# A change to a kernel

A Trainium2 kernel in raw Bass. Each change is traced through the code before it is run; then its result is given, and at the end why.

## The inputs

From the reference program:

~~~python
D_MODEL = 1024
BATCH = 1
SEQ = 512
DEPTH = 2
N_MIXERS = 2
N_A_LAYERS = (DEPTH + 1) // 2
N_B_LAYERS = DEPTH // 2
RMS_EPS = 1e-6
NEG_INF = -1e30
A_GROUPS = ((128, 1), (512, 4), (2048, 16))
A_N_GROUPS = len(A_GROUPS)
A_HEADS = 16
A_HEAD_DIM = D_MODEL // A_HEADS
A_WIDTH = A_HEADS * A_HEAD_DIM
A_IN_WIDTH = A_N_GROUPS * 3 * A_WIDTH
ROPE_THETA = 10000.0
B_HEADS = 4
B_KEY_DIM = D_MODEL // 2 // B_HEADS
B_VAL_DIM = D_MODEL // B_HEADS
B_QK_WIDTH = B_HEADS * B_KEY_DIM
B_V_WIDTH = B_HEADS * B_VAL_DIM
B_GATE_RANK = 16
B_GATE_TAU = 16.0
B_CHUNK = 64
B_IN_WIDTH = 2 * B_QK_WIDTH + 2 * B_V_WIDTH + 2 * B_GATE_RANK
FFN_HIDDEN = -(-8 * D_MODEL // (3 * 256)) * 256
MIX_WIDTH = D_MODEL
N_HEADS = 8
QK_NOPE_DIM = 64
QK_ROPE_DIM = 32
V_HEAD_DIM = 64
Q_LORA_RANK = 384
KV_LORA_RANK = 256
ATTN_WIDTH = N_HEADS * V_HEAD_DIM
Q_BLOCK = 128
CONV_WIDTH = MIX_WIDTH - ATTN_WIDTH
CONV_GROUPS = 8
CONV_K = 3
PROJ_WIDTH = sum(PROJ_SPLITS)
D_FF = 2816
N_MOD = 9
def setup_inputs(seed=0):
    out = dict(first_inputs(seed))
    for name, value in second_inputs(seed + 1).items():
        if name != "x":
            out[name + "_2"] = value
    return out
def setup_inputs(seed=0):
    import zlib
    import numpy as np
    out = dict(_drawn_inputs(seed))
    spreads = {}
    factors = {'a_q_norm': 8.0,
     'a_k_norm': 8.0,
     'b_gate_bias_f': 2.941,
     'b_gate_bias_b': 2.733,
     'b_out_norm': 4.473,
     'q_a_norm_2': 4.09,
     'ffn2_norm_2': 3.193,
     'ffn1_norm_2': 3.742,
     'attn_out_norm_2': 2.996,
     'conv_out_norm_2': 2.797}
    for name, (base, spread) in spreads.items():
        noise = np.random.default_rng([zlib.crc32(name.encode()), seed]).standard_normal(out[name].shape)
        drawn = base * np.exp(spread * noise) if base else spread * noise
        out[name] = __import__('jax').numpy.asarray(drawn.astype(out[name].dtype))
    for name, factor in factors.items():
        out[name] = (out[name] * factor).astype(out[name].dtype)
    return out
~~~

## The kernel

This version passes the check below. Parts that the changes do not touch are left out, as marked.

~~~python
from contextlib import ExitStack, contextmanager
import concourse.bass as bass
from concourse import mybir
F32 = mybir.dt.float32
F32R = mybir.dt.float32r
U8 = mybir.dt.uint8
BF16 = mybir.dt.bfloat16
I32 = mybir.dt.int32
ACT = mybir.ActivationFunctionType
ALU = mybir.AluOpType
ds = bass.ds
AxisListType = mybir.AxisListType
P = 128
T = 512
D = 1024
KT = D // P
FT = 22
PARTS = ((0, 8), (8, 7), (15, 7))
RING = 3
# ... lines 20 to 31 left out
def weight_tiles_of(m):
    u, r = divmod(m, 4)
# ... lines 34 to 38 left out
    GLA_TILES += [("q", _h), ("k", _h), ("v", 2 * _h), ("v", 2 * _h + 1)]
GLA_TILES += [("r", _j) for _j in range(8)]
GLA_FIRST = {"q": 0, "k": 4, "v": 8, "r": 16}
# ... lines 42 to 65 stand in the diff
    for name, n in (("attn_norm", 16), ("ffn_norm", 16), ("a_gain", 12), ("b_out_norm", 8), ("b_bias", 8),
                    ("final_norm", 8), ("c", 8), ("rope2", 4), ("b_ada", 144), ("layer", 98)):
        PC[name] = at
# ... lines 69 to 73 left out
class TilePos:
    def __init__(self):
        self.n = 0
        self.p = 0
        self.uses = [0, 0, 0]
        self.loops = []
    def count(self, k):
        c = self.n + k
        for var, per, _ in self.loops:
            c = c + var * per
        return c
    def free(self, a):
        i = self.n + a
        return self.count(a + 1 if i >= RING else a + RING - i)
    def slot(self, a=0):
# ... lines 89 to 95 stand in the diff
    def step(self):
        self.uses[self.slot()] += 1
        self.n += 1
        self.p += 1
# ... lines 100 to 114 left out
def tile_loop(eng, pos, iters, per, uses=None, chain=None, links=0):
    start, marks, before = pos.n, chain.n if chain else 0, list(pos.uses)
    uses = uses or (per // RING,) * RING
# ... lines 118 to 129 left out
    pos.n = start + per * iters
    pos.uses = [b + u * iters for b, u in zip(before, uses)]
class NormSems:
    def __init__(self, sem, name, kt):
        self.kt = kt
# ... lines 135 to 145 left out
class Norm:
    def __init__(self, sems, first=0, every=1, set=0):
        self.first, self.every, self.set, self.kt = first, every, set, sems.kt
# ... lines 149 to 154 left out
def program(nc, A, out):
    ctx = ExitStack()
    with ctx:
# ... lines 158 to 172 left out
        SBUF_END = nc.sbuf_top
# ... lines 174 to 196 left out
        ident = fixed("ident", [P, P])
# ... lines 198 to 224 left out
        early = Region(qk1_at, qk1_at + 2 * 6 * T * 4)
# ... lines 226 to 231 left out
        beside = Region(norm_at, norm_end)
# ... lines 233 to 274 left out
        blk2 = Region(shared_at, SBUF_END)
        cq_hi = blk2("cq_hi", [P, 3, T], F32R)
        cq_lo = blk2("cq_lo", [P, 3, T], F32R)
        ckv_hi = blk2("ckv_hi", [P, 2, T], F32R)
        ckv_lo = blk2("ckv_lo", [P, 2, T], F32R)
        q2 = blk2("q2", [P, 2, T])
# ... lines 281 to 287 stand in the diff
        gain2 = blk2("gain2", [P, T])
        nmax2 = blk2("nmax2", [P, 4])
        lsum2 = blk2("lsum2", [P, 2, 4])
        linv2 = blk2("linv2", [P, 4])
        qscale = blk2("qscale", [P, 4])
        ss2 = blk2("ss2", [P, 8])
        norm2 = blk2("norm2", [P, 4, 4])
        blk2.at = max(blk2.at, ffn1st.at)
        gs = blk2("gs", [P, 2, 3, 8])
        shift = blk2("shift", [P, 2, 3, 8])
        gate = blk2("gate", [P, 2, 3, 8])
        rope2 = blk2("rope2", [P, T])
        mask2 = blk2("mask2", [P, T])
        acc2 = blk2("acc2", [P, T])
        o_at = blk2.at
        o_tok = blk2("o_tok", [P, 4, T])
        once = Region(o_at, blk2.at)
# ... lines 305 to 307 left out
        k_early = Region(a_at_byte, a_at_byte + KT * T * 4)("k_early", [P, 4, T])
        conv = Region(a_at_byte + (KT + 4) * T * 4, a_at_byte + 2 * KT * T * 4)("conv", [P, 4, T])
        def k_of(h):
            return k_early[:, h, :] if h < 4 else k_late[:, h - 4, :]
        psP = ctx.enter_context(nc.psum_tensor("psP", [P, RING, T], F32))
        psS = ctx.enter_context(nc.psum_tensor("psS", [P, 2, 2 * T], F32))
# ... lines 314 to 318 left out
        evac_done = sem("evac_done")
# ... lines 320 to 335 left out
        N_co = Norm(NormSems(sem, "conv", 4))
# ... lines 337 to 367 left out
        gain_turned, gain_ready, kpe_ready, key_scale_ready, qscale_ready, q2_ready = (
            sem(n) for n in ("gain_turned", "gain_ready", "kpe_ready", "key_scale_ready", "qscale_ready", "q2_ready"))
        scores2, masked2, exp2_done, turned2, probT2_ready, pv2_done, o2_ready = (
# ... lines 371 to 376 stand in the diff
            return par[:, PC[name] + i:PC[name] + i + n]
        def lc(l, name, i=0, n=1):
            return pc("layer", l * LAYER_COLS + LC[name] + i, n)
        h_split = (lambda kt: h_hi[:, kt, :]), (lambda kt: h_lo[:, kt, :])
        a_split = (lambda kt: a_hi[:, kt, :]), (lambda kt: a_lo[:, kt, :])
        cq_split = (lambda kt: cq_hi[:, kt, :]), (lambda kt: cq_lo[:, kt, :])
# ... lines 383 to 385 left out
        def _(sp):
            pos = TilePos()
            def load(src, cols=D):
                sp.wait_ge(lo_done, pos.free(0))
                sp.dma_start(raw[:, pos.slot(), 0:cols], src).then_inc(landed[pos.slot()], 16)
                pos.step()
            def load_many(src, count, cols=D):
                if count >= RING:
                    with tile_loop(sp, pos, count // RING, RING) as it:
# ... lines 395 to 400 left out
            def block2_consts():
                sp.wait_ge(N_ffn1.acc_ready, N_ffn1.turns(0) + 1)
                sp.dma_start(mask2[:, :], A["mask2"]).then_inc(blk2_in, 16)
                sp.dma_start(posn[:, :], A["positions"].broadcast_to((P, T))).then_inc(blk2_in, 16)
# ... lines 405 to 422 left out
            sp.dma_start(ident[:, :], A["ident"]).then_inc(consts_in, 16)
# ... lines 424 to 465 left out
            for l in range(2):
# ... lines 467 to 469 left out
                for (kind, k), cols in zip(MIXER[6:], MIXER_COLS[6:]):
                    if kind == "q":
                        load(one(A["uq"], l * 8 + k), cols)
                    elif kind in "KV":
                        if k == 0:
                            s = pos.slot()
                            dst = raw[:, s, :].rearrange("p (k h c) -> p k h c", k=2, h=8)
                            src = A["ukv"][8 * l:8 * l + 8].rearrange("h p (k c) -> k p h c", k=2)
                            half = slice(0, 64) if kind == "K" else slice(64, P)
                            sp.wait_ge(lo_done, pos.free(0))
                            for kt in range(2):
                                sp.dma_start(dst[:, kt, :, :], src[kt, :, :, half]).then_inc(landed[s], 16)
                        pos.step()
                    else:
                        load(one(A["mix_in"], l * 17 + (5 + 3 * k + ("gate_c", "value", "gate_b").index(kind))))
# ... lines 485 to 491 left out
        def _(pool):
# ... lines 493 to 495 left out
            for F in (F0, F1):
                pool.wait_ge(F.norm.acc_ready, F.norm.turns(0) + 1)
# ... lines 498 to 503 stand in the diff
            chain = Chain(act, scalar_chain)
            copy = ACT.Copy
            def hi(a, cols):
                act.wait_ge(landed[pos.slot(a)], pos.landed(a))
                act.wait_ge(tile_done, pos.free(a))
                s = pos.slot(a)
                nc.scalar.activation(w_hi[:, s, 0:cols], raw[:, s, 0:cols], copy).then_inc(hi_done, 1)
            def evac(func=copy, m=P, **kw):
                act.wait_ge(tile_done, pos.count(RING + 1))
                act.wait_ge(y_used, pos.free(0))
                s = pos.slot()
                nc.scalar.activation(ybuf[0:m, s, :], psP[0:m, s, :], func, **kw).then_inc(evac_done, 1)
                pos.step()
            def project(gate_col=None):
# ... lines 518 to 525 stand in the diff
                elif gate_col is None:
                    evac()
                else:
                    evac(scale=gate_col(m))
# ... lines 530 to 532 left out
            def norm(N, l, dst, sh=None, only_std=False, only_hi=False):
# ... lines 534 to 537 left out
                for m in range(N.kt):
                    act.wait_ge(N.t_ready, N.turns(l) * N.kt + (m + 1))
                    if sh is None:
                        i = nc.scalar.activation(dst(m), tb[:, m % 2, :], copy)
# ... lines 542 to 572 left out
            nc.scalar.activation(spare[:, :], pc("c", 0, 8), copy).then_inc(evac_done, RING)
            def qkv_high(n):
# ... lines 575 to 586 left out
                nc.scalar.activation(by_kt(qkv_hi(n)), by_tile(raw[:, s, :]), copy).then_inc(hi_done, 1)
# ... lines 588 to 593 left out
            def phases_of(k):
                kts = slice(4 * k, 4 * k + 4)
                dst = a_hi[:, kts, :].rearrange("p k (r q) -> p k r q", r=4)
                src = h_hi[:, kts, :].bitcast(F32)
# ... lines 598 to 604 left out
            def first_values(m):
                act.wait_ge(tile_done, RING + m + 1)
                e, j = divmod(m, 4)
                nc.scalar.activation(v0[:, 4 * e:4 * e + 4, j, :], psP[:, m % RING, :].rearrange("p (t c) -> p t c", t=4), copy)\
                    .then_inc(evac_done, 1)
# ... lines 610 to 636 left out
            def copied(n):
                act.wait_ge(turned1, n + 1)
                nc.scalar.activation(probT1[:, n % 2, :], psS[:, 1, 0:T], copy).then_inc(probT1_ready, 1)
# ... lines 640 to 644 left out
            def mixed(p):
                act.wait_ge(pv1_done, p * 4 + 4)
                act.wait_ge(mix_ready, p + 1)
                nc.scalar.activation(o1[:, :].rearrange("p (q r) -> p r q", r=4),
                                     psM[:, :].rearrange("p (r q) -> p r q", r=4), copy).then_inc(o1_ready, 1)
# ... lines 650 to 704 left out
            def keys_turned(h, d):
                act.wait_ge(ket_done, h * 2 + (d + 1))
                nc.scalar.activation(ket[:, d, :, :], gla_banks[1].rearrange("p (b c) -> p b c", c=P), copy).then_inc(ket_ready, 1)
            def output(h, b):
                act.wait_ge(og_done, h * 4 + (b + 1))
                nc.scalar.activation(og[:, h, b, :], gla_banks[b % 2][:, 0:256], copy).then_inc(og_ready, 1)
# ... lines 711 to 754 left out
            for l in range(2):
# ... lines 756 to 760 left out
                first = pos.n
                def prep(k, early=0):
                    cols = MIXER_COLS[k]
                    if not cols:
                        return
                    kind = MIXER[k][0] if k < len(MIXER) else "wo"
                    lands[k % RING] += 2 if kind in "KV" else 1
                    s = pos.slot(first + k - pos.n)
                    act.wait_ge(landed[s], 16 * lands[k % RING])
                    act.wait_ge(tile_done, first + k + 1 - early)
                    nc.scalar.activation(w_hi[:, s, 0:cols], raw[:, s, 0:cols], copy).then_inc(hi_done, 4 if kind in "KV" else 1)
# ... lines 772 to 775 left out
                def split(m):
                    N, dst, k, name = (N_cq, cq_hi, m, "q_a") if m < 3 else (N_ckv, ckv_hi, m - 3, "kv_a")
                    act.wait_ge(evac_done, pos.count(RING))
                    nc.scalar.activation(dst[:, k, :], ybuf[:, pos.slot(-1), :], copy, scale=lc(l, name, k)).then_inc(N.hi_ready, 1)
                for m in range(5):
# ... lines 781 to 785 left out
                    if m == 3:
                        act.wait_ge(gain_turned, l + 1)
                        nc.scalar.activation(gain2[:, :], psS[:, 0, T:2 * T], copy).then_inc(gain_ready, 1)
                rstd_by_log(N_cq)
                rstd_by_log(N_ckv)
                evac(m=64)
                evac()
                prep(K_STEP, early=3)
                def values(b):
                    if b == 0:
                        act.wait_ge(N_ckv.rstd_ready, N_ckv.turns(l) + 1)
                    act.wait_ge(tile_done, pos.count(RING + 1))
                    nc.scalar.activation(v_all[:, b, :], psP[:, pos.slot(), :], copy, scale=small[:, 1, 2, b:b + 1]).then_inc(evac_done, 1)
                    pos.step()
                values(0)
# ... lines 801 to 828 stand in the diff
                    act.wait_ge(ovar_ready, l * 4 + i + 1)
                    chain.link(nc.scalar.activation(norm2[:, i, 1:2], norm2[:, i, 0:1], ACT.Ln))
                    nc.scalar.activation(norm2[:, i, 2:3], norm2[:, i, 1:2], ACT.Exp, scale=-0.5).then_inc(ostd_ready, 1)
                def attn_hi(i):
                    act.wait_ge(ao_turned, l * 4 + i + 1)
                    nc.scalar.activation(a_hi[:, 0:4, i * P:(i + 1) * P], psS[:, i % 2, 0:T].rearrange("p (k c) -> p k c", k=4), copy)\
                        .then_inc(ao_hi, 1)
                def conv_hi(m):
                    act.wait_ge(N_co.t_ready, N_co.turns(l) * 4 + (m + 1))
                    nc.scalar.activation(a_hi[:, 4 + m, :], tb[:, m % 2, :], copy).then_inc(N_co.hi_ready, 1)
# ... lines 839 to 864 stand in the diff
                for a, s in enumerate(lands):
                    pos.uses[(pos.p + a - len(MIXER)) % RING] = s - 1
                project(lambda m: gate[:, l, 1, m:m + 1])
                norm(N_f2, l, h_split[0], lambda m: shift[:, l, 2, m:m + 1])
# ... lines 869 to 871 left out
        def _(pe):
            pos = TilePos()
            def slot_ready(a=0):
                pe.wait_ge(lo_done, pos.count(RING + 1 + a))
                pe.wait_ge(evac_done, pos.free(a))
            def highs(rhs, n, kt, s):
                hi, lo = w_hi[:, s, kt * P:kt * P + P], w_lo[:, s, kt * P:kt * P + P]
                nc.tensor.matmul(psP[:, s, :], hi, rhs[0](kt), start=(n == 0), stop=False)
                nc.tensor.matmul(psP[:, s, :], lo, rhs[0](kt), start=False, stop=False)
            def lows(K, rhs, n, kt, s):
                mm = nc.tensor.matmul(psP[:, s, :], w_hi[:, s, kt * P:kt * P + P], rhs[1](kt), start=False, stop=(n == K - 1))
                if n == K - 1:
                    mm.then_inc(tile_done, 1)
# ... lines 885 to 887 left out
            def tile(K, rhs, before=None, beside=None):
                slot_ready()
                for kt in range(K):
                    if before:
                        before(kt)
                    for work in (beside or {}).get(kt, ()):
                        work()
                    highs(rhs, kt, kt, pos.slot())
                    lows(K, rhs, kt, kt, pos.slot())
                for work in (beside or {}).get(K, ()):
                    work()
                pos.step()
            def tiles(count, K, rhs, before=None):
# ... lines 901 to 923 left out
            def stats(N, l, src, dst):
                pe.wait_ge(N.acc_ready, N.turns(l) + 1)
                token_sums(src, dst).then_inc(N.stat_ready, 1)
            def spread(N, l, dst):
                pe.wait_ge(N.rstd_ready, N.turns(l) + 1)
                for b in range(4):
                    mm = nc.tensor.transpose(dst[:, b * P:(b + 1) * P],
                                             small[:, N.set, 2, b:b + 1].broadcast_to((P, P)), ident[:, :])
                mm.then_inc(N.bc_ready, 1)
# ... lines 933 to 953 left out
            def ffn(F, l):
                for n, (f0, nf) in enumerate(PARTS):
                    if n == 0:
                        two_tiles(KT, h_split, h_wait(F.norm, l))
# ... lines 958 to 961 left out
                    if F.ada is None:
                        tiles(KT, nf, a_split, before=a_wait)
                    else:
                        g = (F.ada * len(PARTS) + n) * 2
                        for m in range(KT):
                            beside = {}
                            if m == 1:
                                beside = {k: [lambda k=k: ada_sums(g, 2 * k - 2, 2 * k)] for k in range(1, 7)}
                            elif m == KT - 1:
                                beside = {k: [lambda k=k: ada_sums(g + 1, 2 * k - 2, 2 * k)] for k in range(1, 7)}
                            tile(nf, a_split, before=a_wait if m == 0 else None, beside=beside)
            pe.wait_ge(consts_in, 32)
            pe.wait_ge(vector_chain, 1)
            nc.tensor.matmul(psP[:, 0, 0:1], ident[:, :], ones[:, 0:1], start=True, stop=True).then_inc(tile_done, RING)
# ... lines 976 to 983 left out
            def token_tile(m, src, steps=None):
                u, r = divmod(m, 4)
                pe.wait_ge(evac_done, pos.free(0))
# ... lines 987 to 995 left out
            def token_highs(m, src, kt):
# ... lines 997 to 999 left out
                hi, lo = weights_at(m, kt)
# ... lines 1001 to 1003 left out
            def token_lows(m, src, kt):
                r = m % 4
                hi, _ = weights_at(m, kt)
# ... lines 1007 to 1029 left out
            def scores(g):
                p, r = divmod(g, 4)
                s_at = p % 2
                pe.wait_ge(qk1_ready, 8 * p + 4 + r + 1)
                if g:
                    pe.wait_ge(masked1, 2 * g)
                for n in (1, 2):
                    q_at, k_at = (2, 3) if n == 1 else (4, 5)
                    for o in (0, 64):
                        nc.tensor.matmul(psS[:, 0, 8 * o + P * (n + 1):8 * o + P * (n + 2)],
                                         qk1[o:o + 64, s_at, q_at, r * P:(r + 1) * P],
                                         qk1[o:o + 64, s_at, k_at, r * P:(r + 1) * P], start=True, stop=True)
                for j in range(4):
                    a, e = max(0, 64 - P * j), min(256, T + 64 - P * j)
                    for o in (0, 64):
                        mm = nc.tensor.matmul(psS[32 * j:32 * j + 32, 0, 8 * o + a:8 * o + e],
                                              qk1[o:o + 64, s_at, 1, r * P + 32 * j:r * P + 32 * j + 32],
                                              qk1[o:o + 64, s_at, 0, P * j - 64 + a:P * j - 64 + e], start=True, stop=True)
                        if j == 3:
                            mm.then_inc(scores1, 1)
            def turn(n):
                pe.wait_ge(prob1_ready, n + 1)
                if n:
                    pe.wait_ge(probT1_ready, n)
                for j in range(4):
                    mm = nc.tensor.transpose(psS[:, 1, j * P:(j + 1) * P], prob1[n % 2][:, j * P:(j + 1) * P], ident[:, :])
                mm.then_inc(turned1, 1)
            def weigh(g):
# ... lines 1058 to 1078 left out
            pe.wait_ge(evac_done, pos.free(0))
            pe.wait_ge(evac_done, pos.free(1))
# ... lines 1081 to 1089 left out
            for m in range(2, TOKEN_TILES):
                steps = {k: [] for k in range(KT)}
# ... lines 1092 to 1108 left out
            units = iter([(kt, a) for kt in range(KT - 1) for a in range(2)] + [(kt, 2) for kt in range(4)])
# ... lines 1110 to 1143 left out
            def evacuated(i):
                pe.wait_ge(evac_done, RING + first_tile + i + 1)
# ... lines 1146 to 1189 left out
            def out_block(h, b):
# ... lines 1191 to 1194 left out
                steps = [(slice(0, P), attng[:, b * P:(b + 1) * P], vh[:, h % 2, b, :])]
# ... lines 1196 to 1205 left out
            def turn_out(j):
                pe.wait_ge(on_ready, j // 2 + 1)
                if j == 0:
                    consumed(V_TILE[7])
                elif j == 1:
                    pe.wait_ge(logit_ready, 8)
                else:
                    pe.wait_ge(gmix_ready, j)
                dst, e = (turned_v, psM)[j % 2], j % 2
                for b in range(4):
                    mm = nc.tensor.transpose(dst[:, b * P:(b + 1) * P], og[:, j // 2, b, e * P:(e + 1) * P], ident[:, :])
                mm.then_inc(ot_done, 1)
            two_tiles(KT, h_split, h_wait(N_gla, 0))
            for i in range(2, 25):
                g, at = divmod(i - 1, 4)
                h = g - 1
                steps = {k: [] for k in range(KT + 1)}
# ... lines 1223 to 1251 left out
            for l in range(2):
# ... lines 1253 to 1255 left out
                first = pos.n
                two_tiles(KT, h_split, h_wait(N_mix, l))
# ... lines 1258 to 1266 left out
                def consumed2(k):
                    pe.wait_ge(y_used, RING + first + k + 1)
# ... lines 1269 to 1273 left out
                def keys(s, j):
                    slot_ready()
                    for kt in range(2):
                        c = slice(kt * T + j * P, kt * T + (j + 1) * P)
                        nc.tensor.matmul(psP[:, pos.slot(), :], w_hi[:, s, c], ckv_hi[:, kt, :], start=(kt == 0), stop=False)
                        nc.tensor.matmul(psP[:, pos.slot(), :], w_lo[:, s, c], ckv_hi[:, kt, :], start=False, stop=False)
                        mm = nc.tensor.matmul(psP[:, pos.slot(), :], w_hi[:, s, c], ckv_lo[:, kt, :], start=False, stop=(kt == 1))
                    mm.then_inc(tile_done, 1)
                    pos.step()
                def values(s, b):
# ... lines 1284 to 1291 left out
                    pos.step()
                def scores(n):
                    h, i = divmod(n, 4)
# ... lines 1295 to 1306 stand in the diff
                        pe.wait_ge(probT2_ready, l * 32 + n)
# ... lines 1308 to 1314 stand in the diff
                    pe.wait_ge(probT2_ready, l * 32 + n + 1)
                    if i == 0 or h == 7:
                        pe.wait_ge(o2_ready, l * 11 + h + (i if h == 7 else 0))
                    if n == 0:
                        pe.wait_ge(N_cq.var_ready, N_cq.turns(l) + 1)
                    for j in range(i + 1):
                        mm = nc.tensor.matmul(psM[:, i * 64:(i + 1) * 64], probT2[:, n % 2, j * P:(j + 1) * P],
                                              v_all[:, j, h * 64:(h + 1) * 64], start=(j == 0), stop=(j == i))
                    mm.then_inc(pv2_done, 1)
                def turn_out(i):
                    pe.wait_ge(on2_ready, l * 4 + i + 1)
                    if i < 2:
                        pe.wait_ge(masked2, l * 32 + 31 + i)
                    else:
                        pe.wait_ge(ao_ready, l * 4 + i - 1)
                    for k in range(4):
                        mm = nc.tensor.transpose(psS[:, i % 2, k * P:(k + 1) * P], on2[:, k * P:(k + 1) * P], ident[:, :])
                    mm.then_inc(ao_turned, 1)
# ... lines 1333 to 1335 left out
                spread(N_ckv, l, psS[:, 1, T:2 * T])
                values(s, 2)
                values(s, 3)
# ... lines 1339 to 1370 stand in the diff
                    for kt in range(4):
                        highs(a_split, kt, kt, pos.slot(a))
                    if a == 0:
# ... lines 1374 to 1382 stand in the diff
                    pe.wait_ge(N_co.h_ready, N_co.turns(l) * 4 + kt - 3)
                    lows(KT, a_split, kt, kt, pos.slot(a))
                for kt in (4, 5):
# ... lines 1386 to 1390 left out
                for a in range(3):
                    pos.step()
                tiles(KT - 3, KT, a_split)
# ... lines 1394 to 1397 left out
        def _(dve):
# ... lines 1399 to 1401 left out
            def lo_of(a, cols):
                dve.wait_ge(hi_done, pos.count(a + 1))
                s = pos.slot(a)
                v.tensor_tensor(w_lo[:, s, 0:cols], raw[:, s, 0:cols], w_hi[:, s, 0:cols].bitcast(F32), ALU.subtract)\
                    .then_inc(lo_done, 1)
            def y(m=P):
                dve.wait_ge(evac_done, pos.count(RING + 1))
                return ybuf[0:m, pos.slot(), :]
            def used(ins, n=1, wait=True):
                ins.then_inc(y_used, n)
                pos.step()
                if wait:
                    dve.wait_ge(y_used, pos.count(RING))
# ... lines 1415 to 1458 left out
            def scaled(N, l, src, g, dst, sh=None, bc=None):
                dve.wait_ge(N.bc_ready, N.turns(l) + 1)
                def rest(m):
                    dve.wait_ge(N.hi_ready, N.turns(l) * N.kt + (m + 1))
                    hi, low = dst[0](m).bitcast(F32), dst[1](m)
# ... lines 1464 to 1483 left out
            def residual(m, N=None, gate_col=None):
                if N is not None and m == KT - 1:
                    used(v.memset(spare[:, 7:8], 0.0), wait=False)
                    dve.wait_ge(tile_done, pos.count(RING))
                    src = psP[:, pos.slot(-1), :]
# ... lines 1489 to 1492 left out
                    i.then_inc(evac_done, 1)
                    dve.wait_ge(evac_done, pos.count(RING))
# ... lines 1495 to 1499 left out
            def gated(slot_of_a, F, before, ahead):
# ... lines 1501 to 1507 left out
                hi, low = slot_of_a
                chain.link(v.tensor_copy(hi, prod[:, :]))
                v.tensor_tensor(low, prod[:, :], hi.bitcast(F32), ALU.subtract).then_inc(F.a_ready, 1)
# ... lines 1511 to 1600 left out
            var, _, _, aux = smalls(0)
# ... lines 1602 to 1611 left out
            def phases_of(k):
                kts = slice(4 * k, 4 * k + 4)
                dst = a_lo[:, kts, :].rearrange("p k (r q) -> p k r q", r=4)
                src = h_lo[:, kts, :].bitcast(F32)
# ... lines 1616 to 1622 left out
            def tables():
                dve.wait_ge(tables_copied, 1)
                for k in range(12):
                    src, dst = ((cos_t, cosg), (sin_t, sing))[k % 2]
# ... lines 1627 to 1637 left out
            def rotate(m, first):
                i = (m - 8) % 8
                r, tiles, at = i % 4, 4 if i < 4 else 2, 0 if i < 4 else 4
# ... lines 1641 to 1650 left out
                else:
                    v.tensor_tensor(shaped(rot2[:, 0:n], tiles), shaped(bank, tiles)[:, :, :, ::-1, :], table(sing, r, at, tiles),
                                    ALU.mult).then_inc(evac_done, 1)
                    dve.wait_ge(evac_done, RING + m + 1)
# ... lines 1655 to 1664 left out
            def masked(n):
                dve.wait_ge(scores1, n + 1)
                if n >= 2:
                    dve.wait_ge(turned1, n - 1)
                u = n % 8
                stand(u)
                v.tensor_tensor_reduce(prob1[u % 2][:, :], psS[:, 0, T * (u % 2):T * (u % 2) + T], mask1[:, u // 2, :], -0.125, BIG,
                                       ALU.add, ALU.min, nmax1[:, u:u + 1]).then_inc(masked1, 1)
# ... lines 1673 to 1682 left out
            for m in range(TOKEN_TILES + 1):
                k = m - 1
                g, odd = divmod(m - 15, 2)
                turned, sees = g >= 0 and odd, g >= 0 and not odd and g < 29
# ... lines 1687 to 1713 left out
            for g in range(29, 32):
                masked(2 * g)
                masked(2 * g + 1)
                normalised(2 * g)
                normalised(2 * g + 1)
            mixed(7)
            def project(N, gate_col=None, back=False):
# ... lines 1721 to 1728 stand in the diff
            ffn(F0, 0, N_gla, (D, D, D))
            norm(N_gla, 0, lambda m: pc("attn_norm", KT + m))
            mods_of(5)
            def masks_of_gla():
                dve.wait_ge(gla_in, 48)
                v.memset(attng, 0.0)
                for d in range(2):
                    chain.link(v.tensor_copy(pick[:, d, :].rearrange("p (b c) -> p b c", c=P),
                                             pairs[:, d, :].rearrange("p (b c) -> p b c", b=1).broadcast_to((P, 4, P))))
# ... lines 1738 to 1743 left out
            def gate_sums(c):
# ... lines 1745 to 1749 left out
                turn = slice(None, None, -1) if c % 2 else slice(None)
# ... lines 1751 to 1795 left out
            def normed(h):
                dve.wait_ge(gstd_ready, h + 1)
                var, _, inv, aux = smalls(0)
# ... lines 1799 to 1803 left out
            def gated_out(j):
# ... lines 1805 to 1809 left out
                hi, low = a_at(j)
                chain.link(v.tensor_copy(hi, om))
                v.tensor_tensor(low, om, hi.bitcast(F32), ALU.subtract).then_inc(gmix_ready, 1)
# ... lines 1813 to 1877 left out
            for l in range(2):
# ... lines 1879 to 1884 left out
                first = pos.n
                def prep(k):
                    cols = MIXER_COLS[k]
                    if not cols:
                        return
                    kind = MIXER[k][0] if k < len(MIXER) else "wo"
                    wide = 4 if kind in "KV" else 1
                    s = pos.slot(first + k - pos.n)
                    dve.wait_ge(hi_done, first + k + wide)
                    v.tensor_tensor(w_lo[:, s, 0:cols], raw[:, s, 0:cols], w_hi[:, s, 0:cols].bitcast(F32), ALU.subtract)\
                        .then_inc(lo_done, wide)
                for m in range(5):
                    N, hi, lo, k, into, name = (N_cq, cq_hi, cq_lo, m, acc, "q_a") if m < 3 else (N_ckv, ckv_hi, ckv_lo, m - 3, acc2, "kv_a")
# ... lines 1898 to 1902 left out
                def rstd_by_log(N):
                    dve.wait_ge(N.std_ready, N.turns(l) + 1)
                    var, _, inv, aux = smalls(N.set)
# ... lines 1906 to 1916 left out
                v.tensor_tensor(k_early[64:96, 0, :], pe2[0:32, :], prod[0:32, :], ALU.add).then_inc(kpe_ready, 1)
                rstd_by_log(N_ckv)
                def query(h):
                    yq, q = y(), q2[:, h % 2, :]
                    if h >= 2:
                        dve.wait_ge(scores2, l * 32 + 4 * h - 4)
                    chain.mark(v.tensor_tensor(pe2[64:96, :], yq[64:96, :], rope2[64:96, :], ALU.mult))
                    chain.mark(v.tensor_tensor(prod[64:96, :], yq[96:128, :], rope2[96:128, :], ALU.mult))
                    used(v.tensor_copy(q[0:64, :], yq[0:64, :]))
                    chain.sync()
                    v.tensor_tensor(q[64:96, :], pe2[64:96, :], prod[64:96, :], ALU.add).then_inc(q2_ready, 1)
# ... lines 1928 to 1937 stand in the diff
                    bank = psP[:, pos.slot(), :]
                    v.tensor_tensor(k_of(2 * j)[0:64, :], bank[0:64, :], key_scale[0:64, :], ALU.mult)
                    v.tensor_tensor(k_of(2 * j + 1)[0:64, :], bank[64:P, :], key_scale[64:P, :], ALU.mult).then_inc(evac_done, 1)
                    pos.step()
                def gate_c():
                    pos.step()
# ... lines 1944 to 1951 left out
                def gate_b(i):
                    used(v.tensor_tensor(conv[:, i, :], tb[:, 1, :], y(), ALU.mult))
                    squares(N_co, i, conv[:, i, :], acc)
# ... lines 1955 to 1973 stand in the diff
                            gate_c()
                        elif kind == "value":
                            value(k)
                        else:
                            gate_b(k)
                        prep(pos.n - first + 2)
                def output(h, tiles):
                    i = tiles.stop - 1
                    dve.wait_ge(pv2_done, l * 32 + 4 * h + tiles.stop)
                    count = tiles.stop - tiles.start
                    chain.link(v.reciprocal(linv2[:, tiles], lsum2[:, h % 2, tiles]))
                    v.tensor_tensor(o_tok[:, tiles, h * 64:(h + 1) * 64],
                                    psM[:, tiles.start * 64:tiles.stop * 64].rearrange("p (i c) -> p i c", c=64),
                                    linv2[:, tiles].rearrange("p (i o) -> p i o", o=1).broadcast_to((P, count, 64)),
# ... lines 1988 to 1996 left out
                def attn_scaled(i):
                    dve.wait_ge(ostd_ready, l * 4 + i + 1)
                    newton(norm2[:, i, 0:1], norm2[:, i, 2:3], norm2[:, i, 3:4], lambda inv, aux: chain.link(
                        v.scalar_tensor_tensor(inv, aux, 1.5, inv, ALU.add, ALU.mult)))
                    if i:
                        dve.wait_ge(ao_turned, l * 4 + i)
                    else:
                        dve.wait_ge(gain_ready, l + 1)
                    v.scalar_tensor_tensor(on2[:, :], o_tok[:, i, :], norm2[:, i, 2:3], gain2[:, :], ALU.mult, ALU.mult)\
                        .then_inc(on2_ready, 1)
                def attn_lo(i):
                    dve.wait_ge(ao_hi, l * 4 + i + 1)
                    cols = slice(i * P, (i + 1) * P)
                    v.tensor_tensor(a_lo[:, 0:4, cols], psS[:, i % 2, 0:T].rearrange("p (k c) -> p k c", k=4),
                                    a_hi[:, 0:4, cols].bitcast(F32), ALU.subtract).then_inc(ao_ready, 1)
                def conv_scaled(m):
                    if m == 0:
                        dve.wait_ge(N_co.bc_ready, N_co.turns(l) + 1)
                    if m >= 2:
                        dve.wait_ge(N_co.h_ready, N_co.turns(l) * 4 + (m - 1))
                    v.scalar_tensor_tensor(tb[:, m % 2, :], conv[:, m, :], lc(l, "conv_out", m), psS[:, 1, T:2 * T],
                                           ALU.mult, ALU.mult).then_inc(N_co.t_ready, 1)
                def conv_lo(m):
                    dve.wait_ge(N_co.hi_ready, N_co.turns(l) * 4 + (m + 1))
# ... lines 2021 to 2052 stand in the diff
                    conv_scaled(m)
                    if m:
                        conv_lo(m - 1)
# ... lines 2056 to 2157 left out
~~~

## The check

Each version is built for the chip and then run in the instruction-level simulator with its race detector on. The run must end, and the outputs must be finite and agree with the reference within bounds. A version can fail by a data race, a semaphore race, a deadlock, NaN or inf, wrong values, a read of memory that it has not written, or a refusal by the build. The simulator fills memory that was never written with NaN and refuses most reads of bytes that still belong to an earlier tile.

## Change 1, to the kernel above

~~~diff
--- before.py
+++ after.py
@@ -42,24 +42,20 @@
 V_TILE = [GLA_TILES.index(("v", _i)) for _i in range(8)]
 TWO_PI_PARTS = (6.28125, 0.00193500518798828125, 3.0199159819567e-07)
 CONV = [(kind, k) for k in range(4) for kind in ("gate_c", "value", "gate_b")]
-HEAD_CONV = (0, 2, 3, 5, 6, 8, 9, 10, 11)
-HEAD_TILES = [[("q", h + 1)] * (h < 7) + CONV[HEAD_CONV[h]:HEAD_CONV[h + 1]] for h in range(8)]
-HEAD_CHUNKS = [(3, 2, 2, 2, 2, 2, 3, 3), (3, 1, 1, 1, 1, 1, 1, 2)] * 3 + [(3, 1, 1, 1, 1, 1, 1, 2), (1,) * 8]
+BESIDE = [t for k in range(6) for t in (CONV[k], ("q", k + 2))] + CONV[6:11]
+STEP_UNITS = (3, 3, 4, 3) * 7 + (4, 4, 4, 3)
 MIXER = [("c", m) for m in range(5)] + [("pe", 0), ("q", 0)] + [("V", b) for b in range(4)] + [("K", j) for j in range(4)]
-for _tiles_of_head in HEAD_TILES:
-    MIXER += _tiles_of_head
-MIXER += CONV[11:]
+MIXER += [("q", 1)] + BESIDE + CONV[11:]
 K_STEP, V_STEP = MIXER.index(("K", 0)), MIXER.index(("V", 0))
 MIXER_COLS = [{"q": 3 * P}.get(kind, 0 if kind in "KV" and k else D) for kind, k in MIXER] + [D, D, D]
-def beside_head(h):
-    steps = [(kind, k, kt) for kind, k in HEAD_TILES[h] for kt in range(3 if kind == "q" else KT)]
-    chunks, at = [], 0
-    for n in HEAD_CHUNKS[h]:
-        chunks.append(steps[at:at + n])
-        at += n
-    return chunks
-def finished_in(h, chunk):
-    return [(kind, k) for kind, k, kt in beside_head(h)[chunk] if kt == (2 if kind == "q" else KT - 1)]
+def kt_of(kind):
+    return 3 if kind == "q" else KT
+def step_units(n):
+    units = [(kind, k, kt) for kind, k in BESIDE for kt in range(kt_of(kind))]
+    at = sum(STEP_UNITS[:n])
+    return units[at:at + STEP_UNITS[n]]
+def finished_in(n):
+    return [(kind, k) for kind, k, kt in step_units(n) if kt == kt_of(kind) - 1]
 PC = {}
 def _columns():
     at = 0
@@ -89,7 +85,7 @@
         return (self.p + a) % RING
     def landed(self, a):
         s = self.slot(a)
-        c = self.uses[s] + 1
+        c = self.uses[s] + 1 + a // RING
         for var, _, uses in self.loops:
             c = c + var * uses[s]
         return c * 16
@@ -281,7 +277,7 @@
         pe2 = blk2("pe2", [P, T])
         k_late = blk2("k_late", [P, 4, T])
         v_all = blk2("v_all", [P, 4, T])
-        prob2 = blk2("prob2", [P, 2, T])
+        prob2 = blk2("prob2", [P, 3, T])
         probT2 = blk2("probT2", [P, 2, T])
         on2 = blk2("on2", [P, T])
         key_scale = on2
@@ -371,6 +367,7 @@
             sem(n) for n in ("scores2", "masked2", "exp2_done", "turned2", "probT2_ready", "pv2_done", "o2_ready"))
         ovar_ready, ostd_ready, on2_ready, ao_turned, ao_hi, ao_ready = (
             sem(n) for n in ("ovar_ready", "ostd_ready", "on2_ready", "ao_turned", "ao_hi", "ao_ready"))
+        score_bank = psS[:, 0, 0:T], psS[:, 1, 0:T], psS[:, 1, T:2 * T]
         turned_v = psS[:, 0, 0:T]
         gla_banks = psS[:, 0, T:2 * T], psS[:, 1, 0:T], psS[:, 1, T:2 * T]
         def pc(name, i=0, n=1):
@@ -498,6 +495,11 @@
                 for c in range(F.ada * 48, F.ada * 48 + 48):
                     pool.wait_ge(ada_used, c + 1)
                     pool.dma_start(adaw[:, c % ADA_RING, :], A["ada"][c]).then_inc(ada_landed[c % ADA_RING], 16)
+            for l in range(2):
+                pool.wait_ge(kpe_ready, 3 * l + 1)
+                pe_rows = k_early[64:96, 0:1, :]
+                nc.gpsimd.tensor_copy(k_early[64:96, 1:4, :], pe_rows.broadcast_to((32, 3, T))).then_inc(kpe_ready, 1)
+                nc.gpsimd.tensor_copy(k_late[64:96, :, :], pe_rows.broadcast_to((32, 4, T))).then_inc(kpe_ready, 1)
         @block.scalar
         def _(act):
             pos = TilePos()
@@ -518,8 +520,11 @@
                 for m in range(KT):
                     if m == KT - 2:
                         nc.scalar.activation(warm[:, :], ident[:, 0:1], ACT.Sqrt)
+                    if m < KT - 2:
+                        hi(3, D)
                     residual(m == KT - 1, m, gate_col)
-                    hi(2, D)
+                    if m >= KT - 2:
+                        hi(2, D)
             def residual(last, m, gate_col):
                 if last:
                     pos.step()
@@ -801,28 +806,24 @@
                 values(1)
                 act.wait_ge(N_ckv.bc_ready, N_ckv.turns(l) + 1)
                 nc.scalar.activation(key_scale[:, :], psS[:, 1, T:2 * T], copy).then_inc(key_scale_ready, 1)
+                prep(K_STEP + 4, early=6)
                 values(2)
                 values(3)
-                act.wait_ge(kpe_ready, 3 * l + 1)
-                pe_rows = k_early[64:96, 0:1, :]
-                nc.scalar.activation(k_early[64:96, 1:4, :], pe_rows.broadcast_to((32, 3, T)), copy)
-                nc.scalar.activation(k_late[64:96, :, :], pe_rows.broadcast_to((32, 4, T)), copy).then_inc(kpe_ready, 2)
-                prep(K_STEP + 4, early=6)
                 prep(K_STEP + 5, early=3)
                 def exp2(n):
                     h, i = divmod(n, 4)
                     act.wait_ge(masked2, l * 32 + n + 1)
                     if h >= 2 and i == 0:
                         act.wait_ge(o2_ready, l * 11 + h - 1)
-                    pb = prob2[:, n % 2, 0:(i + 1) * P]
+                    pb = prob2[:, n % 3, 0:(i + 1) * P]
                     nc.scalar.activation(pb, pb, ACT.Exp, bias=nmax2[:, i:i + 1], scale=-1.0,
                                          accum_out=lsum2[:, h % 2, i:i + 1]).then_inc(exp2_done, 1)
                 def turned(n):
                     act.wait_ge(turned2, l * 32 + n + 1)
                     cols = (n % 4 + 1) * P
                     nc.scalar.activation(probT2[:, n % 2, 0:cols], psS[:, 0, T:T + cols], copy).then_inc(probT2_ready, 1)
-                def finish(h, chunk):
-                    for _ in finished_in(h, chunk):
+                def finish(tiles):
+                    for _ in tiles:
                         evac()
                         prep(pos.n - first + 2)
                 def attn_std(i):
@@ -839,26 +840,24 @@
                 for j in range(4):
                     pos.step()
                 exp2(0)
+                turned(0)
                 exp2(1)
-                turned(0)
+                prep(K_STEP + 6)
                 act.wait_ge(evac_done, pos.count(RING))
-                prep(K_STEP + 6)
+                finish([("q", 1)])
+                exp2(2)
                 for n in range(32):
-                    h, i = divmod(n, 4)
-                    if n + 2 < 32:
-                        exp2(n + 2)
-                    finish(h, 2 * i)
                     if n + 1 < 32:
                         turned(n + 1)
-                    finish(h, 2 * i + 1)
-                    if n >= 30:
-                        attn_hi(n - 30)
+                    if n + 3 < 32:
+                        exp2(n + 3)
+                    if n >= 29:
+                        attn_hi(n - 29)
                     if n >= 28:
                         attn_std(n - 28)
-                attn_hi(2)
+                    finish(finished_in(n))
                 attn_hi(3)
-                evac()
-                prep(pos.n - first + 2)
+                finish(CONV[11:])
                 rstd_by_log(N_co)
                 for m in range(4):
                     conv_hi(m)
@@ -1295,12 +1294,12 @@
                     if i == 0:
                         pe.wait_ge(q2_ready, l * 8 + h + 1)
                         pe.wait_ge(evac_done, RING + first + K_STEP + h // 2 + 1)
-                        pe.wait_ge(kpe_ready, 3 * l + 3)
-                    if n >= 2:
-                        pe.wait_ge(masked2, l * 32 + n - 1)
+                        pe.wait_ge(kpe_ready, 3 * l + (1 if h == 0 else 2 if h < 4 else 3))
+                    if n >= 3:
+                        pe.wait_ge(masked2, l * 32 + n - 2)
                     keys = (i + 1) * P
-                    nc.tensor.matmul(psS[:, n % 2, 0:keys], q2[0:96, h % 2, i * P:keys], k_of(h)[0:96, 0:keys], start=True, stop=True)\
-                        .then_inc(scores2, 1)
+                    nc.tensor.matmul(score_bank[n % 3][:, 0:keys], q2[0:96, h % 2, i * P:keys], k_of(h)[0:96, 0:keys],
+                                     start=True, stop=True).then_inc(scores2, 1)
                 def turn(n):
                     pe.wait_ge(exp2_done, l * 32 + n + 1)
                     if n:
@@ -1308,7 +1307,7 @@
                     else:
                         pe.wait_ge(gain_ready, l + 1)
                     for j in range(n % 4 + 1):
-                        mm = nc.tensor.transpose(psS[:, 0, T + j * P:T + (j + 1) * P], prob2[:, n % 2, j * P:(j + 1) * P], ident[:, :])
+                        mm = nc.tensor.transpose(psS[:, 0, T + j * P:T + (j + 1) * P], prob2[:, n % 3, j * P:(j + 1) * P], ident[:, :])
                     mm.then_inc(turned2, 1)
                 def weigh(n):
                     h, i = divmod(n, 4)
@@ -1339,32 +1338,30 @@
                 s = pos.slot()
                 keys(s, 0)
                 keys(s, 1)
+                keys(s, 2)
                 scores(0)
-                keys(s, 2)
+                keys(s, 3)
                 scores(1)
-                keys(s, 3)
+                scores(2)
                 turn(0)
-                def fill(h, chunk):
-                    for kind, k, kt in beside_head(h)[chunk]:
-                        K, src = (3, cq_split) if kind == "q" else (KT, h_split)
+                tile(3, cq_split)
+                for n in range(32):
+                    weigh(n)
+                    if n + 3 < 32:
+                        scores(n + 3)
+                    if n + 1 < 32:
+                        turn(n + 1)
+                    if n >= 29:
+                        turn_out(n - 29)
+                    for kind, k, kt in step_units(n):
+                        src = cq_split if kind == "q" else h_split
                         if kt == 0:
                             slot_ready()
                         highs(src, kt, kt, pos.slot())
-                        lows(K, src, kt, kt, pos.slot())
-                        if kt == K - 1:
+                        lows(kt_of(kind), src, kt, kt, pos.slot())
+                        if kt == kt_of(kind) - 1:
                             pos.step()
-                for n in range(32):
-                    h, i = divmod(n, 4)
-                    if n + 2 < 32:
-                        scores(n + 2)
-                    fill(h, 2 * i)
-                    if n + 1 < 32:
-                        turn(n + 1)
-                    fill(h, 2 * i + 1)
-                    weigh(n)
-                    if n >= 29:
-                        turn_out(n - 29)
-                tile(KT, h_split, beside={7: [lambda: turn_out(3)]})
+                tile(KT, h_split, beside={4: [lambda: turn_out(3)]})
                 pe.wait_ge(ao_hi, l * 4 + 4)
                 for a in range(3):
                     slot_ready(a)
@@ -1374,9 +1371,10 @@
                         pe.wait_ge(ao_ready, l * 4 + 4)
                     if a == 1:
                         stats(N_co, l, acc, psS[:, 1, T:2 * T])
+                    if a == 2:
+                        spread(N_co, l, psS[:, 1, T:2 * T])
                     for kt in range(4):
                         lows(2 * KT, a_split, kt, kt, pos.slot(a))
-                spread(N_co, l, psS[:, 1, T:2 * T])
                 def conv_half(kt, a):
                     pe.wait_ge(N_co.hi_ready, N_co.turns(l) * 4 + kt - 3)
                     highs(a_split, kt, kt, pos.slot(a))
@@ -1721,8 +1719,11 @@
                 for m in range(KT):
                     if back:
                         dve.wait_ge(x_back[m], 16)
+                    if m < KT - 2:
+                        lo_of(3, D)
                     residual(m, N, gate_col)
-                    lo_of(2, D)
+                    if m >= KT - 2:
+                        lo_of(2, D)
             project(N_ffn0, back=True)
             norm(N_ffn0, 0, lambda m: pc("ffn_norm", m))
             dve.wait_ge(cact_ready, 1)
@@ -1928,10 +1929,7 @@
                 query(0)
                 v.memset(spare[:, 5:6], 0.0).then_inc(y_used, 8)
                 prep(K_STEP)
-                for b in range(4):
-                    pos.step()
-                dve.wait_ge(evac_done, pos.count(RING))
-                for j in range(4):
+                def keys(j):
                     dve.wait_ge(tile_done, pos.count(RING + 1))
                     if j == 0:
                         dve.wait_ge(key_scale_ready, l + 1)
@@ -1955,19 +1953,19 @@
                 def masked(n):
                     h, i = divmod(n, 4)
                     dve.wait_ge(scores2, l * 32 + n + 1)
-                    if n >= 2:
-                        dve.wait_ge(turned2, l * 32 + n - 1)
+                    if n >= 3:
+                        dve.wait_ge(turned2, l * 32 + n - 2)
                     if n == 0:
                         dve.wait_ge(qscale_ready, l + 1)
                     if n >= 4:
                         dve.wait_ge(exp2_done, l * 32 + n - 3)
                     stand(i)
                     keys = (i + 1) * P
-                    v.tensor_tensor_reduce(prob2[:, n % 2, 0:keys], psS[:, n % 2, 0:keys], mask2[:, T - keys:T],
+                    v.tensor_tensor_reduce(prob2[:, n % 3, 0:keys], score_bank[n % 3][:, 0:keys], mask2[:, T - keys:T],
                                            qscale[:, i:i + 1], BIG, ALU.add, ALU.min, nmax2[:, i:i + 1])\
                         .then_inc(masked2, 1)
-                def finish(h, chunk):
-                    for kind, k in finished_in(h, chunk):
+                def finish(tiles):
+                    for kind, k in tiles:
                         if kind == "q":
                             query(k)
                         elif kind == "gate_c":
@@ -2021,32 +2019,37 @@
                     v.tensor_tensor(a_lo[:, 4 + m, :], tb[:, m % 2, :], a_hi[:, 4 + m, :].bitcast(F32), ALU.subtract)\
                         .then_inc(N_co.h_ready, 1)
                 prep(K_STEP + 4)
+                for b in range(4):
+                    pos.step()
+                dve.wait_ge(evac_done, pos.count(RING))
+                keys(0)
+                keys(1)
+                masked(0)
+                keys(2)
+                masked(1)
+                keys(3)
                 prep(K_STEP + 5)
-                masked(0)
-                masked(1)
+                masked(2)
                 prep(K_STEP + 6)
+                finish([("q", 1)])
                 for n in range(32):
                     h, i = divmod(n, 4)
-                    if n + 2 < 32:
-                        masked(n + 2)
-                    if n >= 29:
-                        attn_scaled(n - 29)
-                    finish(h, 2 * i)
-                    finish(h, 2 * i + 1)
+                    if n + 3 < 32:
+                        masked(n + 3)
                     if 24 <= n < 28:
                         squares_before(n - 24)
-                    if n >= 30:
-                        attn_lo(n - 30)
                     if h == 7:
                         output(h, slice(i, i + 1))
                         squares_after(i)
                     elif i == 3:
                         output(h, slice(0, 4))
-                attn_scaled(3)
-                attn_lo(2)
+                    if n >= 29:
+                        attn_lo(n - 29)
+                    if n >= 28:
+                        attn_scaled(n - 28)
+                    finish(finished_in(n))
                 attn_lo(3)
-                gate_b(3)
-                prep(pos.n - first + 2)
+                finish(CONV[11:])
                 variance(N_co, l, 512, psS[:, 1, T:2 * T], False)
                 rstd_by_log(N_co)
                 for m in range(4):
~~~

### Trace

1. Hunks, in order.
- Tile tables: `HEAD_TILES` becomes `BESIDE` plus `STEP_UNITS`, giving a new order of q and conv tiles in `MIXER`.
- `landed`: adds `a // RING`.
- `prob2`: 2 to 3 slots (+2 KiB). New `score_bank` names three PSUM banks.
- Pool: two `tensor_copy` of the k position rows, incrementing `kpe_ready`.
- `project` (scalar, vector): `hi(3)`/`lo_of(3)` before `residual` for m<6.
- Scalar: `prep(K_STEP+4)` earlier, `% 3`, new loop order.
- PE: scores three ahead, `weigh` first, filler by `step_units`, N_co spread moved.
- Vector: `keys(j)` becomes a function, masked three ahead, new `finish` order.

2. `landed` and `project`. At m=0, `hi(3)` takes tile 3 in the slot of tile 0. The landed count is uses+2, one for tile 0 and one for tile 3. `free(3)` is `count(4)`, so `tile_done >= n+4`, which is tile n finished under the RING offset. m=5 takes tile 8, m=6 (after residual) tile 9, m=7 tile 10, the same set as before. `lo_of(3)` waits `hi_done >= n+4`. Closed by `act.wait_ge(tile_done, pos.free(a))`.

3. Pool copies. Both operands are SBUF, partitions 64 to 95, fp32, so they are legal. `kpe_ready` goes 3l+1 (vector), 3l+2, 3l+3 (pool). Could the second copy count first? The Trainium skill's GPSIMD page says each core takes its share in order and completion needs all eight cores, so the first copy completes first. Head 0 reads `k_early[:, 0]` only and needs 3l+1. Heads 1 to 3 need 3l+2, later heads 3l+3. The PE wait matches.

4. Banks. `psS` is four banks: scores use 0, 2 and 3, and turns use bank 1. Bank 3 last held the N_ckv spread, read by scalar before `key_scale_ready`. `scores(0)` waits for the evacuation of `keys(0)`, which followed that semaphore. `scores(n)` waits `masked2 >= n-2`, the reader of n-3. At the end, n=30 is in bank 0 and n=31 in bank 2. `turn_out(0)` waits 31 and `turn_out(1)` waits 32, which matches.

5. `prob2` and `probT2`. `masked(n)` waits `turned2 >= n-2`, the turn of n-3, for slot n%3. `nmax2` is covered by `exp2_done >= n-3`. `turn(n+1)` follows `weigh(n)` on PE, so `probT2[(n+1)%2]` is past `weigh(n-1)`. These hold.

6. Start-up. PE runs keys 0, 1, 2, scores 0, keys 3, scores 1, 2, turn 0, tile q1. Vector runs keys 0, 1, masked 0, keys 2, masked 1, keys 3, prep 16, masked 2, prep 17, q1. `keys(3)` at index 14 needs only index 11 evacuated. Scalar prep(15) needs `tile_done >= first+10`, which is q0 finished, and K's low part for the load. That comes from vector's `prep(K_STEP)`, which does not wait for values(2). No cycle here.

7. Unit counts. Units are 6·8+6·3+5·8 = 106. `STEP_UNITS` sums to 7·13+15 = 106. Cumulative counts are 3, 6, 10, 13, 16, 19, 23. Tile ends are 8 (gate_c 0), 11 (q2), 19 (value 0), 22 (q3), 30 (gate_b 0). gate_c 0 ends in n=2, q2 in n=3, value 0 in n=5. q2 is needed by `scores(8)` in n=5, so the filler is early enough. q7 ends at 66 in n=20 and is needed in n=25.

8. Order on vector. In the old lists, head 0 was q1, gate_c 0, value 0; head 2 was q3, gate_c 1, value 1; heads 6 and 7 were q7, gate_c 3, then value 3. The value always followed its gate_c directly. Now `BESIDE = [t for k in range(6) for t in (CONV[k], ("q", k + 2))]` gives gate_c 0, q2, value 0. Does anything rely on adjacency?

9. `def gate_c():` shows `pos.step()`. It does not call `y()` or `used`, so the visible body takes a position without incrementing `y_used`. The body of `value` is left out. `used(ins, n=1, ...)` allows a count of 2, and in the passing code the missing increment has to be made up before a later `used` wait can pass. That can be in the value step, which came next.

10. Counts by hand, relative to `first`. The `y_used` baseline is RING, and the memset adds 8 for indices 7 to 14. After q1 (index 15) `y_used` = first+RING+16 and pos.n = first+16. In n=2, `gate_c()` makes pos.n first+17, with `y_used` unchanged. In n=3, `query(2)` does `used(v.tensor_copy(q[0:64, :], yq[0:64, :]))`: `y_used` reaches first+RING+17 and pos.n first+18. Because `wait=True`, vector then executes `dve.wait_ge(y_used, pos.count(RING))`, that is >= first+RING+18.

11. Can another engine supply the missing one? In the printed code, `y_used` is raised by vector's `used` and its memset; scalar and PE only wait on it. Pool's new lines do not touch it. Vector's own `prep(pos.n - first + 2)` after `gate_c` only raises `lo_done`. The value step that would release gate_c's buffer sits behind this wait in the same in-order queue. Vector therefore stops. `q2_ready` for head 2 follows the wait inside `query`, so PE stops at `scores(8)` in n=5 on `q2_ready >= l*8+3`.

12. Even without that stall, a value step that fetched gate_c's tile from the preceding `ybuf` slot would now find q2's. Those lines are left out, and this would come later than the stall.

13. Remaining places. The N_co spread, moved before the `lows` of the last half tile, still waits for `rstd_ready`. Vector runs `finish(CONV[11:])`, then `variance` and `rstd_by_log`. The a=0 to 2 tiles belong to later positions whose low weights are prepared in that same `finish`, so no loop appears in the printed lines. The `prob2` space total cannot be formed from them.

14. Weighing. Bank rotation, slots and pool copies hold. The certain fault on the printed lines is the release count across a separated gate_c and value: vector waits for an increment that only its own later instruction can give. The residual doubt is whether the left-out lines after `pos.step()` release the buffer in `gate_c` itself. The forecast is a hang in the first layer of block 2, at the second query of the loop region (head 2).

Verdict before the run: it deadlocks (chance of passing: 9 in 100).

### Result

The version deadlocked.

~~~text
DeadlockException: Deadlock detected!
simulate(): machine quiescent with 10 timeline(s) still parked — deadlock:
  Core 0: DVE waits for an instruction of its own.
  The program has branches, so an instruction said to be still to come may never run.
  Core 0: DVE is stuck at I-26217 (EventSemaphore, just before kernel.py:1928): y_used (Sem107) is 337 and must be >= 338. DVE I-26232 (TensorTensor, kernel.py:1945) would add 2, but comes 12 instructions after this wait, on the same engine; 162 more instructions would add to it.
  Core 0: SP is stuck at I-1158 (DMACopy, kernel.py:387): lo_done (Sem104) is 340 and must be >= 341. DVE I-26220 (TensorTensor, kernel.py:1895) would add 1, but comes 2 instructions after I-26217, where DVE is stuck; 207 more instructions would add to it.
  Core 0: PL is stuck at I-2645 (TensorCopy, kernel.py:501): kpe_ready (Sem232) is 3 and must be >= 4. DVE I-27792 (TensorTensor, kernel.py:1918) would add 1, but comes 859 instructions after I-26217, where DVE is stuck; 2 more instructions would add to it.
  Core 0: PE is stuck at I-16568 (EventSemaphore, just before kernel.py:1301): q2_ready (Sem235) is 2 and must be >= 3. DVE I-26218 (Tensor
~~~

## Trying a fix

Steps 9 to 11 found this fault. `query(2)` waits for `y_used` 338 at 337, one short, because `gate_c` only steps; the TensorTensor at kernel.py:1945 that would add 2 is likely the left-out `value`. Keeping each pair adjacent in `BESIDE` also answers step 12.

~~~diff
--- before.py
+++ after.py
@@ -43,5 +43,5 @@
 TWO_PI_PARTS = (6.28125, 0.00193500518798828125, 3.0199159819567e-07)
 CONV = [(kind, k) for k in range(4) for kind in ("gate_c", "value", "gate_b")]
-BESIDE = [t for k in range(6) for t in (CONV[k], ("q", k + 2))] + CONV[6:11]
+BESIDE = [("q", 2)] + CONV[0:2] + [("q", 3), CONV[2], ("q", 4)] + CONV[3:5] + [("q", 5), ("q", 6), CONV[5], ("q", 7)] + CONV[6:11]
 STEP_UNITS = (3, 3, 4, 3) * 7 + (4, 4, 4, 3)
 MIXER = [("c", m) for m in range(5)] + [("pe", 0), ("q", 0)] + [("V", b) for b in range(4)] + [("K", j) for j in range(4)]
@@ -1920,4 +1920,6 @@
                 def query(h):
                     yq, q = y(), q2[:, h % 2, :]
+                    if h:
+                        dve.wait_ge(q2_ready, l * 8 + h)
                     if h >= 2:
                         dve.wait_ge(scores2, l * 32 + 4 * h - 4)
~~~

Each `gate_c` is now followed by its `value`, so the double release comes before any other `used` wait. Units stay 106. Queries 2 to 7 end in steps 0, 6, 10, 15, 16, 20, before steps 5, 9, 13, 17, 21, 25 need them, and after the scores they wait for. Neighbouring queries share `pe2` and `prod`; the `q2_ready` wait covers that. Left-out code and the new Pool copies remain the risk. Chance of passing: 68 in 100.

The patched version passed the check.

The run confirms that with each `value` straight after its `gate_c` the layers finish with agreeing outputs (not run on a chip). That cures the fault. It gives up the strict alternation of query and conv tiles: `("q", 5)` and `("q", 6)` are now neighbours. The `q2_ready` wait was never tested alone and may be more order than needed. That adjacency "also answers step 12" is a guess at the left-out body of `value`.

## Why change 1 failed

The rule comes from the code and the message, which supplies the size of the late increment because the body of `value` is left out. When a handler moves the position without raising `y_used`, the increment must be made up before the wait of the next `used` that waits: a `used` in between with `wait=True`, as in `query`, waits for a count that is still short. The old `HEAD_TILES` always put each value straight after its gate_c, which protected these lines.

A chip would most likely hang too (not run). The wait can be met only from behind it on one engine's stream, and the Trainium skill's page on hangs names unsatisfiable semaphore waits as a cause.

The trace in hindsight. The forecast of a hang was right. Steps 8 to 11 decided it. Step 9's guess that the value step makes up the increment, with its body left out, agrees with the reported addition of 2.

Step 14 is false in "at the second query of the loop region (head 2)": q1 is finished before `for n in range(32)`, so head 2 is the first query in that loop and the third of the layer. Step 13 is false where it says that the low weights of the a=0 to 2 tiles are prepared in `finish(CONV[11:])`: that call handles one tile, and its `prep(pos.n - first + 2)` prepares only the a=2 tile. The a=0 and a=1 tiles are prepared by the `finish` calls inside the loop, and the patched version ran through this place.

The result settles step 14's doubt whether unseen lines of `gate_c` release the buffer: they do not. Step 12 rested on left-out lines and stays unsettled; the patched version keeps gate_c and value adjacent, so the case does not arise there.

To carry over. When a change reorders a list of tiles that several engines consume, check for each kind whether its handler raises the release semaphore itself or leaves that to the next handler, and replay the position against the semaphore through each new neighbour pair.
